# A change to a kernel

A Trainium2 kernel in raw Bass. Each change is traced through the code before it is run; then its result is given, and at the end why.

## The inputs

From the reference program:

~~~python
D_MODEL = 1024
BATCH = 1
SEQ = 1024
DEPTH = 2
DEC_BATCH = 1
DEC_SEQ = 32
PAST_LEN = 512
CHUNK = 64
N_MIXERS = 2
N_ATT = (DEPTH + N_MIXERS - 1) // N_MIXERS
N_REC = DEPTH // N_MIXERS
EPS = 1e-6
N_HEADS = 8
ATT_WIDTH = D_MODEL
HEAD_DIM = ATT_WIDTH // N_HEADS
N_KV_HEADS = 2
GROUP = N_HEADS // N_KV_HEADS
KV_WIDTH = N_KV_HEADS * HEAD_DIM
IDX_HEADS = 8
IDX_DIM = 128
MAX_SELECT = 256
QBLK = 128
ROPE_THETA = 10000.0
ATT_SCALE = HEAD_DIM ** -0.5
IDX_SCALE = (IDX_HEADS * IDX_DIM) ** -0.5
ATT_IN = 2 * ATT_WIDTH + 2 * KV_WIDTH + IDX_HEADS * IDX_DIM + IDX_DIM + IDX_HEADS
REC_HEADS = 8
REC_DK = 128
REC_DV = D_MODEL // REC_HEADS
REC_KW = REC_HEADS * REC_DK
REC_WIDTH = REC_HEADS * REC_DV
REC_IN = 2 * REC_KW + 2 * REC_WIDTH
kernel_name = 'dsa_hgrn2_streaming_step'
_drawn_inputs = setup_inputs
def setup_inputs(seed: int = 0) -> dict:
    key = jax.random.key(seed)
    ks = jax.random.split(key, 14)
    nrm = lambda kk, shape, scale: jax.random.normal(kk, shape, jnp.float32) * scale
    return {
        'x_prompt': nrm(ks[0], (BATCH, SEQ, D_MODEL), 1.0),
        'x_sample': nrm(ks[1], (DEC_BATCH, DEC_SEQ, D_MODEL), 1.0),
        'cache_k': nrm(ks[2], (N_ATT, DEC_BATCH, PAST_LEN, N_KV_HEADS, HEAD_DIM), 1.0),
        'cache_v': nrm(ks[3], (N_ATT, DEC_BATCH, PAST_LEN, N_KV_HEADS, HEAD_DIM), 1.0),
        'cache_kidx': nrm(ks[4], (N_ATT, DEC_BATCH, PAST_LEN, IDX_DIM), 1.0),
        'state_rec': nrm(ks[5], (N_REC, DEC_BATCH, REC_HEADS, REC_DK, REC_DV), 0.3),
        'norm_w': 1.0 + nrm(ks[6], (DEPTH, D_MODEL), 0.02),
        'final_norm_w': 1.0 + nrm(ks[7], (D_MODEL,), 0.02),
        'att_w_in': nrm(ks[8], (N_ATT, D_MODEL, ATT_IN), D_MODEL ** -0.5),
        'att_w_out': nrm(ks[9], (N_ATT, ATT_WIDTH, D_MODEL), ATT_WIDTH ** -0.5),
        'rec_w_in': nrm(ks[10], (N_REC, D_MODEL, REC_IN), D_MODEL ** -0.5),
        'rec_w_out': nrm(ks[11], (N_REC, REC_WIDTH, D_MODEL), REC_WIDTH ** -0.5),
        'rec_gnorm_w': 1.0 + nrm(ks[12], (N_REC, REC_HEADS, REC_DV), 0.02),
        'rec_lb_logits': nrm(ks[13], (N_REC, REC_KW), 0.5),
    }
def setup_inputs(seed=0):
    import zlib
    import numpy as np
    out = dict(_drawn_inputs(seed))
    spreads = {}
    factors = {'state_rec': 7.621, 'final_norm_w': 2.863, 'rec_gnorm_w': 5.538}
    for name, (base, spread) in spreads.items():
        noise = np.random.default_rng([zlib.crc32(name.encode()), seed]).standard_normal(out[name].shape)
        drawn = base * np.exp(spread * noise) if base else spread * noise
        out[name] = __import__('jax').numpy.asarray(drawn.astype(out[name].dtype))
    for name, factor in factors.items():
        out[name] = (out[name] * factor).astype(out[name].dtype)
    return out
~~~

## The kernel

This version passes the check below. Parts that the changes do not touch are left out, as marked.

~~~python
from contextlib import ExitStack
import numpy as np
import concourse.bass as bass
from concourse import mybir
ALU = mybir.AluOpType
ACT = mybir.ActivationFunctionType
AX = mybir.AxisListType
F32 = mybir.dt.float32
F32R = mybir.dt.float32r
BF16 = mybir.dt.bfloat16
U32 = mybir.dt.uint32
U8 = mybir.dt.uint8
# ... lines 13 to 15 left out
SEQ, DEC, PAST = 1024, 32, 512
# ... lines 17 to 21 left out
HEADS, KVH, GROUP, HD = 8, 2, 4, 128
# ... lines 23 to 34 left out
for _i in range(HEADS):
    TILES += [Q0 + P * _i, Z0 + P * _i]
RH, DK, DV = 8, 128, 128
REC_Q, REC_F, REC_V, REC_Z = range(4)
REC_TILES = [(_part, _head) for _head in range(RH) for _part in (REC_F, REC_Q, REC_V, REC_Z)]
# ... lines 40 to 42 left out
def rows(t):
    return DEC if t == SAMPLE else P
def span(t):
    return slice(t * P, t * P + rows(t))
def keys(t):
    return KEYS_S if t == SAMPLE else P * (t + 1)
class Space:
    def __init__(self, nc, start):
        self.nc, self.at = nc, start
# ... lines 52 to 57 left out
def build(nc, io):
    with ExitStack() as ctx:
        def sem(name):
            return ctx.enter_context(nc.semaphore(name))
# ... lines 62 to 70 left out
        S = dict(io=io, sem=sem, ps=ps, wide=wide, ident=ident, columns=columns, half=half, stats=stats,
                 lo_at=lo_at, third_at=third_at, rest_at=rest_at)
# ... lines 73 to 84 left out
        S["q_dram"] = nc.dram_tensor("q_rotated", (HEADS, HD, T), F32, kind="Internal").ap()
        S["h_dram"] = nc.dram_tensor("residual", (T, D), F32, kind="Internal").ap()
        S["g_dram"] = nc.dram_tensor("gated", (RH, DV, T), F32, kind="Internal").ap()
# ... lines 88 to 93 left out
        S["score"] = space("score", [P, sum(keys(t) for t in range(2, NT))])
        S["open"] = space("open_mask", [P, 3 * P])
        v_at = space.at - (3 * P + sum(keys(t) for t in range(2, NT)) - PAST // P * 384) * 4
# ... lines 97 to 102 left out
        S["q_first"] = Space(nc, space.at)("q_first", [P, 2, HEADS, P])
# ... lines 104 to 125 left out
def split_normed(dve, S, layer, bank, g, t, tr_ready, count, hi_done, lo_done, act_hi_done=None):
# ... lines 127 to 133 left out
    else:
        own = count if layer else t + 1
        dve.tensor_tensor(hi, x, w.unsqueeze(2).to_broadcast([P, 4, r]), ALU.mult).then_inc(hi_done, 1)
        dve.wait_ge(hi_done, own)
    for k in range(4):
        last = dve.scalar_tensor_tensor(S["hn_lo"][:, 4 * g + k, span(t)], x[:, k], w[:, k:k + 1],
                                        hi[:, k].bitcast(F32), ALU.mult, ALU.subtract)
# ... lines 141 to 150 left out
def out_weights_lo(engine, S, c):
    (ks, cols), n = weight_pieces()[c], c // 2
    engine.wait_ge(S["wo_hi_done"], c + 1)
    engine.tensor_tensor(S["wo_lo"][:, ks, cols], S["wo_raw"][:, ks, cols], S["wo_hi"][n][:, ks, :].bitcast(F32),
                         ALU.subtract).then_inc(S["wo_lo_done"], 1)
# ... lines 156 to 171 left out
def norm_stats_pool(pool, stats, half, t, squares_ready, count, pool_order, rstd_ready):
    r = rows(t)
    pool.wait_ge(squares_ready, count)
    pool.tensor_scalar(stats[0:r, 1, t:t + 1], stats[0:r, 0, t:t + 1], 1.0 / D, EPS, ALU.mult,
# ... lines 176 to 214 left out
def input_norm(nc, S):
    io, sem, ps, wide = S["io"], S["sem"], S["ps"], S["wide"]
# ... lines 217 to 300 left out
    def vector(dve):
        def scale(t):
# ... lines 303 to 306 left out
            dve.scalar_tensor_tensor(xn[0:r, t % 2, :], xin[0:r, t % 3, :], stats[0:r, 2, t:t + 1],
                                     norm_w[0:r], ALU.mult, ALU.mult).then_inc(xn_ready, 1)
# ... lines 309 to 355 left out
def attention_project(nc, S):
    io, sem, ps, wide, hn = S["io"], S["sem"], S["ps"], S["wide"], (S["hn_hi"], S["hn_lo"])
# ... lines 358 to 363 left out
    at, off = {}, 0
    for t in itiles:
        at[t] = off
        off += keys(t)
    units = []
    for c, col in enumerate(tiles):
        if col == K0 + P:
            for t in itiles:
                for piece in range((keys(t) + 511) // 512):
# ... lines 373 to 380 left out
    N = len(units)
    dves = [u[0] == "rope" for u in units]
    n_act = list(range(N + 1))
    n_dve = [sum(dves[:i]) for i in range(N + 1)]
    n_rope = [sum(u[0] in ("rope", "q") for u in units[:i]) for i in range(N + 1)]
    n_q = [sum(u[0] == "q" for u in units[:i]) for i in range(N + 1)]
    n_score = [sum(u[0] == "score" for u in units[:i]) for i in range(N + 1)]
    first_score = next(i for i, u in enumerate(units) if u[0] == "score")
    last_of_tile = {u[1]: i for i, u in enumerate(units) if u[0] != "score"}
    after = {}
# ... lines 391 to 409 left out
    act_read, dve_read = sem("act_read"), sem("dve_read")
    sin_done, cos_done, rope_done, ki_s_done = sem("sin_done"), sem("cos_done"), sem("rope_done"), sem("ki_s_done")
    scored, order = sem("scored"), sem("select_order")
# ... lines 413 to 425 left out
    if True:
        def sync(sp):
# ... lines 428 to 460 left out
            for stored_q in q_stored:
                sp.wait_ge(stored_q, 16 * n_q[N] // 2)
# ... lines 463 to 466 left out
        S["units_read"], S["ropes_read"], S["k_rows_out"] = (act_read, n_act[N]), (dve_read, n_dve[N]), k_out
        def tensor(pe):
# ... lines 469 to 486 left out
            for i, (kind, c, part, target) in enumerate(units):
# ... lines 488 to 491 left out
                if i >= 4:
                    if n_act[i - 3]:
                        pe.wait_ge(act_read, n_act[i - 3])
                    if n_dve[i - 3]:
                        pe.wait_ge(dve_read, n_dve[i - 3])
# ... lines 497 to 503 left out
                else:
                    t, n = target, keys(target)
# ... lines 506 to 514 left out
        def scalar(act):
# ... lines 516 to 525 left out
            def count_signs(step):
                act.wait_ge(proposed, step + 1)
                for i in SIGNED:
                    t = itiles[i]
                    act.activation(signs[0:rows(t), 0:keys(t)], score[0:rows(t), at[t]:at[t] + keys(t)], ACT.Sign,
# ... lines 531 to 534 left out
            for i, (kind, c, part, target) in enumerate(units):
# ... lines 536 to 554 left out
                else:
                    s, r, n = n_score[i], rows(target), keys(target)
# ... lines 557 to 568 left out
        def gpsimd(pool):
# ... lines 570 to 575 left out
            def add_sine():
                if pending:
# ... lines 578 to 580 left out
                    else:
                        pool.wait_ge(dve_read, n_dve[i + 1])
# ... lines 583 to 585 left out
            for i, (kind, c, part, target) in enumerate(units):
# ... lines 587 to 593 left out
                pool.tensor_tensor(swapped[:, r % 3, :], swapped[:, r % 3, :],
                                   sin[:, part * CW:(part + 1) * CW], ALU.mult).then_inc(sin_done, 1)
                if kind == "q":
                    pool.tensor_tensor(rotated(i), rotated(i), cos[:, part * CW:(part + 1) * CW],
                                       ALU.mult).then_inc(cos_done, 1)
# ... lines 599 to 608 left out
        def vector(dve):
            n_order = 0
            def step(instruction):
                nonlocal n_order
                n_order += 1
                instruction.then_inc(order, 1)
            def link(instruction):
                step(instruction)
                dve.wait_ge(order, n_order)
            def tile(i, t):
                return score[0:rows(t), at[t]:at[t] + keys(t)]
            def close(t):
                if t != SAMPLE:
                    step(dve.memset(score[0:BLK, at[t] + keys(t) - BLK:at[t] + keys(t)], FAR))
            def flat(j):
                return sel[:, j, :]
            def begin():
# ... lines 626 to 631 left out
                dve.wait_ge(order, n_order)
                for i, t in enumerate(itiles):
                    count(i, t, 0.0, ALU.is_ge, NI)
                dve.wait_ge(order, n_order)
            def turn():
                link(dve.tensor_tensor(flat(0), counts[:, NI:2 * NI], limits[:, 0, :], ALU.is_ge))
                step(dve.tensor_scalar(flat(1), flat(0), 2.0, -1.0, ALU.mult, ALU.add))
                link(dve.tensor_tensor(flat(2), flat(0), limits[:, 2, :], ALU.mult))
                link(dve.tensor_tensor(flat(2), flat(2), limits[:, 1, :], ALU.add))
                for i, t in enumerate(itiles):
                    step(dve.tensor_scalar(sel[:, 3, i:i + 1], flat(2)[:, i:i + 1], -2.0 if i in SIGNED else -1.0,
                                           keys(t) + 1.0, ALU.mult, ALU.add))
                for i, t in enumerate(itiles):
                    r = rows(t)
                    step(dve.tensor_scalar(tile(i, t), tile(i, t), sel[0:r, 1, i:i + 1], None, ALU.mult))
                dve.wait_ge(order, n_order)
                for t in itiles:
                    close(t)
                dve.wait_ge(order, n_order)
            def count(i, t, bound, op, first):
                r = rows(t)
                dve.wait_ge(order, n_order - (i > 0))
                step(dve.tensor_scalar(marks[0:r, i % 2, 0:keys(t)], tile(i, t), bound, 0.0, op, ALU.add,
                                       accum_out=counts[0:r, first + i:first + i + 1]))
            def search(n):
# ... lines 657 to 660 left out
                def decide():
                    dve.wait_ge(order, n_order)
# ... lines 663 to 670 left out
            def next_float():
                found, up = bits[:, BITS % 2, :], bits[:, (BITS + 1) % 2, :]
                link(dve.tensor_scalar(up, found, 0x7F800000, None, ALU.bitwise_and))
                link(dve.tensor_scalar(up.bitcast(F32), up.bitcast(F32), 2.0 ** -23, None, ALU.mult))
# ... lines 675 to 679 left out
                dve.wait_ge(order, n_order)
# ... lines 681 to 684 left out
                dve.wait_ge(order, n_order)
                link(dve.copy_predicated(found, bits[:, 2, :], up))
            dve.wait_ge(const_in, 48)
            work = [begin, turn]
            begun = False
            for i, (kind, c, part, target) in enumerate(units):
                if kind == "rope":
                    dve.wait_ge(act_read, n_act[i + 1])
                    dst = rotated(i)
                    dve.tensor_tensor(dst, ps[i % 4][:, 0:CW], cos[:, part * CW:(part + 1) * CW],
                                      ALU.mult).then_inc(dve_read, 1)
                elif kind == "score":
                    s, r, n, h = n_score[i], rows(target), keys(target), c
                    size = n if n <= 512 else n // 2
                    dst = score[0:r, at[target] + part * size:at[target] + (part + 1) * size]
                    if s == 0:
                        dve.wait_ge(v_read, NT)
                        dve.wait_ge(cache_tr, 3)
                    dve.wait_ge(act_read, n_act[i + 1])
                    if h == 0:
                        dve.tensor_scalar(dst, relu[0:r, s % 2, 0:size], wi[0:r, target, h:h + 1], None,
                                          ALU.mult).then_inc(scored, 1)
                    else:
                        dve.wait_ge(scored, s)
                        dve.scalar_tensor_tensor(dst, relu[0:r, s % 2, 0:size], wi[0:r, target, h:h + 1], dst,
                                                 ALU.mult, ALU.add).then_inc(scored, 1)
                if kind != "score" and n_score[i] == n_score[N]:
                    if not begun:
                        begun = True
                        dve.wait_ge(scored, n_score[i])
                    if kind == "rope" and work:
                        work.pop(0)()
            for n in range(BITS):
                search(n)
            next_float()
    return dict(sync=sync, tensor=tensor, scalar=scalar, gpsimd=gpsimd, vector=vector)
def attention(nc, S):
    sem, ps, wide, pT, q_dram = S["sem"], S["ps"], S["wide"], S["pT"], S["q_dram"]
    gT, kT, v, ident = S["gT"], S["kT"], S["v"], S["ident"]
    kTs, cv, score, opened = S["kTs"], S["cv"], S["score"], S["open"]
    items = [(t, h) for t in range(NT) for h in range(HEADS)]
    N, LAG, RING = len(items), 4, 5
    masks, off = {0: opened[:, 0:P], 1: opened[:, P:3 * P]}, 0
    for t in range(2, NT):
        masks[t] = score[0:rows(t), off:off + keys(t)]
        off += keys(t)
    def banks(i):
        n = (keys(items[i][0]) + P - 1) // P
        return [(a, min(4, n - a)) for a in range(0, n, 4)]
    first_bank = [sum(len(banks(j)) for j in range(i)) for i in range(N + 1)]
    def key_rows(t, j):
# ... lines 736 to 743 stand in the diff
    w_out = S["io"]["att_w_out"][0].rearrange("(k p) c -> p k c", p=P)
    space = Space(nc, S["lo_at"])
    probs = space("probs", [P, RING, SEQ])
    low = space("low", [P, 3, N])
    q_next = space("q_tile", [P, 2, HEADS, P])
    q_in_first = [sem("q_in_first0"), sem("q_in_first1")]
    def queries(t):
        return (S["q_first"] if t < 2 else q_next)[:, t % 2]
    def wait_queries(engine, t):
        if t < 2:
            engine.wait_ge(q_in_first[t], 16)
        else:
            engine.wait_ge(q_in[t % 2], 16 * (t // 2))
    if True:
        def sync(sp):
            for t in range(NT):
                if t == 2:
                    sp.wait_ge(logits_ready, 1)
                elif t >= 4:
                    sp.wait_ge(logits_ready, HEADS * (t - 1))
                sp.dma_start(queries(t)[:, :, 0:rows(t)],
                             q_dram[:, :, span(t)].rearrange("h p t -> p h t")).then_inc(
                                 q_in_first[t] if t < 2 else q_in[t % 2], 16)
                if t == 3:
                    sp.wait_ge(logits_ready, 2 * HEADS)
                    for ks, cols in weight_pieces():
                        sp.dma_start(S["wo_raw"][:, ks, cols], w_out[:, ks, cols]).then_inc(wo_in, 16)
            S["rows_stored"](sp)
            sp.wait_ge(S["v_stored"], 32)
            sp.wait_ge(wo_in, 64)
        def gpsimd(pool):
            pool.tensor_copy(kTs[:, :, PAST:], kT[:, :, SEQ:T]).then_inc(keys_done, 1)
            for c in range(2):
                out_weights_lo(pool, S, c)
        def tensor(pe):
            def multiply(i):
                t, h = items[i]
                n = keys(t)
                if t == SAMPLE:
                    pe.wait_ge(keys_done, 1)
                if i >= 2:
                    pe.wait_ge(logits_read, i - 1)
                if h == 0:
                    wait_queries(pe, t)
                src = kTs if t == SAMPLE else kT
                for a in range(0, n, 512):
                    e = min(n, a + 512)
                    last = pe.matmul(logits[0:rows(t), i % 2, a:e], queries(t)[:, h, 0:rows(t)],
                                     src[:, h // GROUP, a:e], start=True, stop=True)
                last.then_inc(logits_ready, 1)
            def transpose(i):
                t, h = items[i]
                r = rows(t)
                pe.wait_ge(probs_ready, i + 1)
                for u, (a, n) in enumerate(banks(i), first_bank[i]):
                    if u >= 2:
                        pe.wait_ge(pT_out, u - 1)
                    for j in range(a, a + n):
                        kr = key_rows(t, j)
                        last = pe.transpose(ps[u % 2][0:kr, (j - a) * P:(j - a) * P + r],
                                            probs[0:r, i % RING, j * P:j * P + kr], ident[0:r, 0:r])
                    last.then_inc(pT_ready, 1)
            def mix(g, quarter):
                t, h = items[4 * g]
                kv, r = h // GROUP, rows(t)
                if quarter == 0:
                    pe.wait_ge(pT_out, first_bank[4 * g + 4])
                    if g >= 2:
                        pe.wait_ge(gated, g - 1)
                n = (keys(t) + P - 1) // P
                for j in range((n * quarter + 3) // 4, (n * (quarter + 1) + 3) // 4):
                    kr = key_rows(t, j)
                    src = cv[:, j] if t == SAMPLE and j < PAST // P else v[0:kr, SAMPLE if t == SAMPLE else j]
                    last = pe.matmul(ps[2 + g % 2][:, 0:4 * r].rearrange("p (g q) -> p g q", g=4),
                                     src[:, kv * HD:(kv + 1) * HD], pT[0:kr, g % 2, j, :, 0:r],
                                     start=j == 0, stop=j == n - 1)
                    if j == n - 1:
                        last.then_inc(mixed, 1)
            pe.wait_ge(S["k_rows_out"], NT)
            pe.wait_ge(S["cache_out"], 3)
            for i in range(N + LAG + 4):
                if i == LAG:
                    pe.wait_ge(*S["units_read"])
                    pe.wait_ge(*S["ropes_read"])
                if i < N:
                    multiply(i)
                if 0 <= i - LAG < N:
                    transpose(i - LAG)
                if i >= LAG + 4:
                    mix((i - LAG - 4) // 4, (i - LAG) % 4)
        def vector(dve):
            n_order = 0
            def link(instruction):
                nonlocal n_order
                n_order += 1
                instruction.then_inc(order, 1)
                dve.wait_ge(order, n_order)
            def marking(t):
                i, r, n, x = t - 2, rows(t), keys(t), masks[t]
                sign, bound, left = (sel[0:r, j, i:i + 1] for j in (1, 3, 4))
                above, on, rank = marks[0:r, 0, 0:n], marks[0:r, 1, 0:n], ranks[0:r, 0:n]
                def start():
                    link(dve.tensor_tensor(bound, bits[0:r, 1, i:i + 1].bitcast(F32), sign, ALU.mult))
                    link(dve.tensor_scalar(x, x, sign, None, ALU.mult))
                    if t != SAMPLE:
                        link(dve.memset(x[0:BLK, n - BLK:n], FAR))
                return [
                    start,
                    lambda: link(dve.tensor_scalar(above, x, bound, 0.0, ALU.is_gt, ALU.add,
                                                   accum_out=counts[0:r, i:i + 1])),
                    lambda: link(dve.tensor_scalar(on, x, bound, None, ALU.is_equal)),
                    lambda: link(dve.tensor_tensor(left, limits[0:r, 0, i:i + 1], counts[0:r, i:i + 1], ALU.subtract)),
                    lambda: link(dve.tensor_tensor_scan(rank, on, on, 0.0, ALU.add, ALU.max)),
                    lambda: link(dve.scalar_tensor_tensor(rank, rank, left, on, ALU.is_le, ALU.mult)),
                    lambda: link(dve.scalar_tensor_tensor(rank, rank, 1.0, above, ALU.subtract, ALU.add)),
                    lambda: link(dve.tensor_scalar(x, rank, OFF, None, ALU.mult)),
                ]
            def shift(i):
                t, h = items[i]
                r, n = rows(t), keys(t)
                dve.wait_ge(logits_ready, i + 1)
                if i >= RING:
                    dve.wait_ge(pT_ready, first_bank[i - RING + 1])
# ... lines 867 to 880 stand in the diff
                dve.tensor_tensor(gT[:, h:h + 4, span(t)],
                                  ps[2 + g % 2][:, 0:4 * rows(t)].rearrange("p (g q) -> p g q", g=4),
                                  gT[:, h:h + 4, span(t)], ALU.mult).then_inc(gated, 1)
            dve.wait_ge(S["open_done"], 3)
            dve.wait_ge(*S["units_read"])
            S["rows_stored"](dve)
            for i in range(N + 12):
                if i < N:
                    t, h = items[i]
                    if h == 0 and 2 <= t + 1 < NT:
                        steps = marking(t + 1)
                    shift(i)
# ... lines 893 to 899 stand in the diff
            for i in range(N + LAG):
                if i < N:
                    t, h = items[i]
                    r, n = rows(t), keys(t)
                    act.wait_ge(logits_read, i + 1)
                    act.activation(probs[0:r, i % RING, 0:n], probs[0:r, i % RING, 0:n], ACT.Exp, scale=-1.0,
                                   bias=low[0:r, 0, i:i + 1], accum_out=low[0:r, 1, i:i + 1]).then_inc(exp_done, 1)
                if i >= LAG:
                    t, h = items[i - LAG]
                    g = (i - LAG) // 4
                    if g >= 2 and h % 4 == 0:
                        act.wait_ge(mixed, g - 1)
                    for u, (a, m) in enumerate(banks(i - LAG), first_bank[i - LAG]):
                        kr = key_rows(t, a)
                        act.wait_ge(pT_ready, u + 1)
                        act.copy(pT[0:kr, g % 2, a:a + m, h % 4, 0:rows(t)],
                                 ps[u % 2][0:kr, :].rearrange("p (j q) -> p j q", j=4)[:, 0:m, 0:rows(t)]
                                 ).then_inc(pT_out, 1)
                if i in (6 * HEADS, 7 * HEADS):
                    act.wait_ge(wo_in, 64)
                    out_weights_hi(act, S, i // HEADS - 6)
    return dict(sync=sync, tensor=tensor, scalar=scalar, gpsimd=gpsimd, vector=vector)
def out_and_recur(nc, S):
    first, later = attention_out(nc, S), recurrence(nc, S)
    with nc.Block() as block:
        @block.sync
        def _(sp):
            first["sync"](sp)
            later["sync"](sp)
        @block.tensor
        def _(pe):
            first["tensor"](pe)
            later["tensor"](pe)
        @block.scalar
        def _(act):
            first["scalar"](act)
            later["scalar"](act)
        @block.gpsimd
        def _(pool):
            first["gpsimd"](pool)
            later["gpsimd"](pool)
        @block.vector
        def _(dve):
            first["vector"](dve)
            later["vector"](dve)
def attention_out(nc, S):
    io, sem, ps, wide = S["io"], S["sem"], S["ps"], S["wide"]
    stats, half, gT, ident = S["stats"], S["half"], S["gT"], S["ident"]
    w_lo_done, x_in = S["wo_lo_done"], [sem("x2_in0"), sem("x2_in1")]
    g_hi_done, g_lo_done, shifted = sem("g_hi_done"), sem("g_lo_done"), sem("sample_rows")
    out_ready, h_ready, squares_ready = sem("out_ready"), sem("h_ready"), sem("sq1")
    mean_ready, rstd_ready, hn_scaled = sem("mean1"), sem("rstd1"), sem("hn_scaled")
# ... lines 952 to 954 left out
    space.at = S["wo_at"] + KT * D * 4
# ... lines 956 to 965 left out
    if True:
# ... lines 967 to 1001 left out
        def vector(dve):
# ... lines 1003 to 1010 left out
            for c in range(2, 4):
                out_weights_lo(dve, S, c)
            for t in range(NT):
# ... lines 1014 to 1033 left out
                dve.tensor_scalar(hn[0:r, :], h[0:r, t % 2, :], stats[0:r, 2, t:t + 1], None,
                                  ALU.mult).then_inc(hn_scaled, 1)
# ... lines 1036 to 1073 left out
    part, head = REC_TILES[c]
# ... lines 1075 to 1084 left out
def recurrence(nc, S):
    io, sem, ps, wide, hn = S["io"], S["sem"], S["ps"], S["wide"], (S["hn_hi"], S["hn_lo"])
    g_dram, ident, columns, half = S["g_dram"], S["ident"], S["columns"], S["half"]
    SLOTS = REC_SLOTS
    PER_HEAD = 12
    products, at = [], {}
    def plan(kind, head, g, level=None):
        at[kind, head, g, level] = len(products)
# ... lines 1093 to 1097 left out
    for p in range(RH):
        for g in range(3):
            plan("v_T", p, g)
        if p:
            for g in range(3):
                plan("out_T", p - 1, g)
        for g in range(3):
            plan("k_T", p, g)
# ... lines 1106 to 1112 left out
    for g in range(3):
        plan("out_T", RH - 1, g)
    by_act = [u[0] in ("k_T", "v_T", "out") for u in products]
    n_act = [sum(by_act[:i]) for i in range(len(products) + 1)]
    n_dve = [i - n for i, n in enumerate(n_act)]
    def states_done(head):
        return n_dve[at["state", head, 2, None] + 1]
# ... lines 1120 to 1126 left out
    STORED = RH - 2
    const_in, lb_exp, lb_done = sem("rec_const_in"), sem("lb_exp"), sem("lb_done")
    acc_ready, acc_read = sem("racc_ready"), sem("racc_read")
    product_ready, act_read, dve_read = sem("product_ready"), sem("pact_read"), sem("pdve_read")
    diff_ready, exp_done = sem("diff_ready"), sem("decay_done")
# ... lines 1132 to 1136 left out
    order = sem("rec_order")
# ... lines 1138 to 1149 left out
    kbT = space("k_to_end_rows", [P, NT, DK])
# ... lines 1151 to 1161 left out
    bound = space("bound", [P, 6, RH])
# ... lines 1163 to 1178 left out
    if True:
        def sync(sp):
# ... lines 1181 to 1189 left out
            sp.wait_ge(acc_ready, RH * PER_HEAD)
# ... lines 1191 to 1195 left out
        def tensor(pe):
            def project(i):
                c, part = divmod(i, 3)
                if i >= 4:
                    pe.wait_ge(acc_read, i - 3)
                elif i >= 2:
                    pe.wait_ge(S["out_read"], 2 * SAMPLE - 3 + i)
                else:
                    pe.wait_ge(S["sample_read"], i + 1)
                if i < 3:
                    pe.wait_ge(S["hn_lo1"], 2 * (((part + 1) * CW + P - 1) // P))
                if part == 0:
                    pe.wait_ge(lo_done, c + 1)
                last = product(pe, ps[i % 4][:, 0:CW], [lambda n, x=x: x[:, c % SLOTS, n, :] for x in w],
                               [lambda n, x=x: x[:, n, part * CW:(part + 1) * CW] for x in hn])
                last.then_inc(acc_ready, 1)
            def multiply(kind, head, g, level=None):
                i = at[kind, head, g, level]
                if i >= 4:
                    if n_act[i - 3]:
                        pe.wait_ge(act_read, n_act[i - 3])
                    if n_dve[i - 3]:
                        pe.wait_ge(dve_read, n_dve[i - 3])
                tokens, cs, r = group(g)
                slot = head % 2
                for j, c in enumerate(range(cs.start, cs.stop)):
                    out = wide[0:r, i % 4, j * P:(j + 1) * P]
                    at_c = slice(c * P, c * P + r)
                    if kind == "k_T":
                        if j == 0 and g == 0:
                            pe.wait_ge(k_scaled, 8 * head + 1)
                        last = pe.transpose(out, kb[:, at_c], ident[:])
                    elif kind == "v_T":
                        if j == 0 and g == 0:
                            pe.wait_ge(acc_read, head * PER_HEAD + 9)
                        last = pe.transpose(out, vT[:, at_c], ident[:])
                    elif kind == "state":
                        if j == 0:
                            pe.wait_ge(act_read, n_act[max(at["k_T", head, g, None], at["v_T", head, g, None]) + 1])
                        last = pe.matmul(wide[:, i % 4, j * P:(j + 1) * P], kbT[0:r, c, :], v[0:r, slot, c, :],
                                         start=True, stop=True)
                    elif kind == "pairs":
                        if j == 0:
                            pe.wait_ge(q_scaled, 8 * head + 2 + level)
                            pe.wait_ge(k_scaled, 8 * head + 2 + level)
                        left, right = (k[:, slot, at_c], q[:, slot, at_c]) if level == LEVELS else (
                            levels[:, level, at_c], levels[:, level, at_c])
                        last = pe.matmul(out[:, 0:r], left, right, start=True, stop=True)
                    elif kind == "out":
                        if j == 0 and g == 0:
                            pe.wait_ge(q_scaled, 8 * head + 1)
                            pe.wait_ge(dve_read, states_done(head))
                        if j == 0:
                            pe.wait_ge(dve_read, n_dve[at["pairs", head, g, LEVELS - 1] + 1])
                        last = pe.matmul(out, pairs[0:r, c, 0:r], v[0:r, slot, c, :], start=True, stop=c == 0)
                        if c:
                            state = s0[:, slot, :] if g == 2 else states[:, c - 1, :]
                            last = pe.matmul(out, qb[:, at_c], state, start=False, stop=True)
                    else:
                        if j == 0 and g == 0:
                            pe.wait_ge(out_done, 2 * (head + 1))
                        last = pe.transpose(wide[:, i % 4, j * P:j * P + r], o[0:r, c, :], ident[0:r, 0:r])
                last.then_inc(product_ready, 1)
            project(0)
            project(1)
            S["turn_sample"](pe)
            project(2)
            for p in range(RH):
# ... lines 1264 to 1280 stand in the diff
                for level in [LEVELS] + list(range(LEVELS)):
                    for g in pair_groups(level):
                        multiply("pairs", p, g, level)
                for g in range(3):
                    multiply("out", p, g)
            for g in range(3):
                multiply("out_T", RH - 1, g)
        def scalar(act):
            def read_projection(i):
                head, j = divmod(i, PER_HEAD)
                slot, (part, third) = head % 2, divmod(j, 3)
                function = (ACT.Sigmoid, ACT.Silu, ACT.Copy, ACT.Silu)[part]
                dst = (k[:, slot], q[:, slot], vT, zT[:, slot])[part]
                act.wait_ge(acc_ready, i + 1)
                act.activation(dst[:, third * CW:(third + 1) * CW], ps[i % 4][:, 0:CW], function).then_inc(acc_read, 1)
            def read_product(kind, head, g, dst):
                i = at[kind, head, g, None]
                tokens, cs, r = group(g)
                n = cs.stop - cs.start
                act.wait_ge(product_ready, i + 1)
                src = wide[0:r, i % 4, :].rearrange("p (c x) -> p c x", x=P)[:, 0:n]
                act.copy(dst[0:r, cs, :], src).then_inc(act_read, 1)
            act.wait_ge(lb_done, 1)
            act.activation(bound[:, 1, :], bound[:, 0, :], ACT.Exp).then_inc(lb_exp, 1)
            def forget_gate(head):
# ... lines 1306 to 1312 stand in the diff
            def decay(head, j):
                x = qb[:] if j == 0 else kb[:] if j == 1 else (
                    levels[:, j - 2, 0:SEQ if j - 2 < LEVELS and P >> (j - 1) >= DEC else T])
                act.wait_ge(diff_ready, 9 * head + 1 + j)
                act.activation(x, b[:, 0:T] if j == 0 else x, ACT.Exp).then_inc(exp_done, 1)
            def split(c):
                if SLOTS <= c < len(REC_TILES):
                    rec_weights_hi(act, S, c)
            def final_weights_hi(c):
                ks, cols = weight_pieces()[c]
                act.wait_ge(wf_in[c], 16)
                act.copy(S["wf_hi"][:, ks, cols], S["wf_raw"][:, ks, cols]).then_inc(wf_hi_done, 1)
            forget_gate(0)
            split(SLOTS)
            for p in range(RH):
                u = p * PER_HEAD
                if p >= 2:
                    act.wait_ge(q_scaled, 8 * (p - 1))
                for j in range(3, 6):
                    read_projection(u + j)
                split(4 * p + 1 + SLOTS)
                for j in range(5):
                    decay(p, j)
                if p:
                    act.wait_ge(product_ready, at["v_T", p - 1, 2, None] + 1)
                if p == 0:
                    wait_h_stored(act)
                for j in range(6, 9):
                    read_projection(u + j)
# ... lines 1342 to 1360 stand in the diff
                    read_product("out", p, g, o)
            final_weights_hi(3)
        def gpsimd(pool):
            def split(c):
                if SLOTS <= c < len(REC_TILES):
                    rec_weights_lo(pool, S, c)
            def keep(head):
                pool.wait_ge(g_ready, head + 1)
                pool.tensor_scalar(k[:, head % 2, :], k[:, head % 2, :], -1.0, 1.0, ALU.mult, ALU.add).then_inc(k_ready, 1)
            def store_gated(head):
                pool.wait_ge(dve_read, n_dve[at["out_T", head, 2, None] + 1])
                pool.dma_start(g_dram[head], gT[:]).then_inc(g_stored, 16)
            keep(0)
            split(SLOTS)
            for head in range(RH):
                slot = head % 2
                if head >= 2:
                    pool.wait_ge(product_ready, at["out", head - 2, 2, None] + 1)
                    pool.wait_ge(dve_read, states_done(head - 2))
                pool.dma_start(s0[:, slot, :], io["state_rec"][0, 0, head]).then_inc(s0_in[slot], 16)
                split(4 * head + 1 + SLOTS)
                pool.wait_ge(k_ready, head + 1)
                pool.wait_ge(exp_done, 9 * head + 2)
                pool.tensor_tensor(kb[:], kb[:], k[:, slot, :], ALU.mult).then_inc(k_scaled, 1)
                for level in range(LEVELS):
                    if level == 3:
                        split(4 * head + 2 + SLOTS)
                    m = P >> (level + 1)
                    x = level_view(levels[:, level], m)[:, :, 0, :]
                    pool.wait_ge(exp_done, 9 * head + 3 + level)
                    pool.tensor_tensor(x, x, level_view(k[:, slot], m)[:, :, 0, :],
                                       ALU.mult).then_inc(k_scaled, 1)
                pool.wait_ge(exp_done, 9 * head + 9)
                pool.wait_ge(k_scaled, 8 * head + 7)
                x = level_view(k[:, slot], 1)[:, :, 1, :]
                pool.tensor_tensor(x, x, level_view(levels[:, LEVELS], 1)[:, :, 0, :],
                                   ALU.mult).then_inc(k_scaled, 1)
                split(4 * head + 3 + SLOTS)
                if 1 <= head <= STORED:
                    store_gated(head - 1)
                if head + 1 < RH:
                    keep(head + 1)
                    split(4 * head + 4 + SLOTS)
                else:
                    for c in range(2):
                        final_weights_lo(pool, c)
                for c in range(2):
                    cs, r = ((slice(0, SAMPLE), P), (slice(SAMPLE, NT), DEC))[c]
                    pool.wait_ge(act_read, n_act[at["out", head, 1 + c, None] + 1])
                    pool.tensor_tensor(squares[0:r, cs], o[0:r, cs], o[0:r, cs], ALU.mult).then_inc(squares_done, 1)
                pool.wait_ge(sums_done, 2 * head + 2)
                pool.tensor_scalar(sums[:, 1, :], sums[:, 0, :], 1.0 / DV, EPS, ALU.mult, ALU.add).then_inc(mean_done, 1)
# ... lines 1413 to 1415 left out
                pool.wait_ge(dve_read, states_done(head))
# ... lines 1417 to 1419 left out
            for stored in state_stored:
                pool.wait_ge(stored, 32 * (RH // 2))
        def vector(dve):
            n_order = 0
            def link(instruction):
                nonlocal n_order
                n_order += 1
                instruction.then_inc(order, 1)
                dve.wait_ge(order, n_order)
# ... lines 1429 to 1434 left out
            link(dve.reciprocal(bound[:, 2, :], bound[:, 1, :]))
            link(dve.tensor_tensor(bound[:, 3, :], bound[:, 1, :], bound[:, 2, :], ALU.mult))
            link(dve.tensor_tensor(bound[:, 4, :], bound[:, 3, :], bound[:, 3, :], ALU.subtract))
            link(dve.tensor_scalar(bound[:, 5, :], bound[:, 4, :], -1.0, 1.0, ALU.mult, ALU.add))
            dve.wait_ge(const_in, 32)
            link(dve.tensor_copy(masks[:].rearrange("p l t -> p (l t)"), wide_masks))
            def gate_out(head):
                if head >= STORED:
                    dve.wait_ge(acc_ready, RH * PER_HEAD)
                for g in range(3):
                    i = at["out_T", head, g, None]
# ... lines 1446 to 1449 left out
                    dve.scalar_tensor_tensor(gT[:, tokens] if head < STORED else S["gT"][:, head, tokens],
                                             wide[:, i % 4, 0:(cs.stop - cs.start) * r], columns[:, 3, head:head + 1],
                                             zT[:, head % 2, tokens], ALU.mult, ALU.mult).then_inc(dve_read, 1)
            def differences(head):
# ... lines 1454 to 1457 left out
                dve.tensor_tensor_scan(b[:, 0:T], reset[:], logs[:], 0.0, ALU.mult, ALU.add).then_inc(diff_ready, 1)
# ... lines 1459 to 1477 left out
            def scale_queries(head):
                slot = head % 2
                dve.wait_ge(exp_done, 9 * head + 1)
                link(dve.tensor_copy(decay_end[:, 0:SAMPLE], qb[:, P - 1:SEQ:P]))
                link(dve.tensor_copy(decay_end[:, SAMPLE:NT], qb[:, T - 1:T]))
                dve.tensor_tensor(qb[:], qb[:], q[:, slot, :], ALU.mult).then_inc(q_scaled, 1)
                for level in range(LEVELS):
                    m = P >> (level + 1)
                    x = level_view(levels[:, level], m)[:, :, 1, :]
                    dve.wait_ge(exp_done, 9 * head + 3 + level)
                    dve.tensor_tensor(x, x, level_view(q[:, slot], m)[:, :, 1, :], ALU.mult).then_inc(q_scaled, 1)
                dve.wait_ge(exp_done, 9 * head + 9)
                dve.wait_ge(q_scaled, 8 * head + 7)
                x = level_view(q[:, slot], 1)[:, :, 1, :]
                dve.tensor_tensor(x, x, level_view(levels[:, LEVELS], 1)[:, :, 1, :], ALU.mult).then_inc(q_scaled, 1)
            def forget(head):
                dve.wait_ge(acc_read, head * PER_HEAD + 3)
                dve.tensor_scalar(k[:, head % 2, :], k[:, head % 2, :], bound[:, 5, head:head + 1], bound[:, 4, head:head + 1], ALU.mult,
# ... lines 1496 to 1498 left out
            def carry(head):
# ... lines 1500 to 1504 left out
                for g in range(3):
# ... lines 1506 to 1508 left out
                    for j, c in enumerate(range(cs.start, cs.stop)):
# ... lines 1510 to 1519 left out
                        last = dve.scalar_tensor_tensor(new, old, decay_end[:, c:c + 1], part, ALU.mult, ALU.add)
                        if c == cs.stop - 1:
                            last.then_inc(dve_read, 1)
                            dve.wait_ge(dve_read, n_dve[i + 1])
                        else:
                            link(last)
            def select_pairs(head):
                for g in range(3):
# ... lines 1528 to 1532 left out
                    dve.tensor_tensor(pairs[0:r, cs, 0:r], part, twos[0:r, 0:r].unsqueeze(1).to_broadcast([r, n, r]),
                                      ALU.mult).then_inc(dve_read, 1)
                before = {g: at["pairs", head, g, LEVELS] for g in range(3)}
                for level in range(LEVELS):
                    for g in pair_groups(level):
# ... lines 1538 to 1546 left out
                        dve.wait_ge(dve_read, n_dve[before[g] + 1])
                        dve.copy_predicated(dst, mask.unsqueeze(1).to_broadcast([r, n, blocks, m]), part).then_inc(dve_read, 1)
# ... lines 1549 to 1554 left out
            def norm(head):
                dve.wait_ge(rstd_done, head + 1)
                for c, (cs, r) in enumerate(sets):
                    n = cs.stop - cs.start
                    x = o[0:r, cs]
                    dve.tensor_tensor(x, x, sums[0:r, 2, cs].unsqueeze(2).to_broadcast([r, n, DV]),
                                      ALU.mult).then_inc(out_done, 1)
            forget(0)
            for p in range(RH):
# ... lines 1564 to 1567 left out
                if p + 1 < RH:
# ... lines 1569 to 1572 left out
            norm_sums(RH - 1)
            norm(RH - 1)
            final_weights_lo(dve, 3)
            gate_out(RH - 1)
    return dict(sync=sync, tensor=tensor, scalar=scalar, gpsimd=gpsimd, vector=vector)
def final_out(nc, S):
    io, sem, ps = S["io"], S["sem"], S["ps"]
# ... lines 1580 to 1593 left out
    with nc.Block() as block:
# ... lines 1595 to 1618 left out
        def _(dve):
# ... lines 1620 to 1624 left out
            for t in range(NT):
# ... lines 1626 to 1644 left out
                dve.scalar_tensor_tensor(y[0:r, t % 2, :], h[0:r, t % 2, :], stats[0:r, 2, t:t + 1], fw[0:r, :],
                                         ALU.mult, ALU.mult).then_inc(y_ready, 1)
# ... lines 1647 to 1675 left out
OUTPUTS = [("y_prompt", (1, SEQ, D)), ("y_sample", (1, DEC, D)), ("k_prompt", (1, 1, SEQ, KVH, HD)),
           ("v_prompt", (1, 1, SEQ, KVH, HD)), ("kidx_prompt", (1, 1, SEQ, 128)),
           ("state_rec_prompt", (1, 1, RH, DK, DV)), ("k_sample", (1, 1, DEC, KVH, HD)),
           ("v_sample", (1, 1, DEC, KVH, HD)), ("kidx_sample", (1, 1, DEC, 128)),
           ("state_rec_sample", (1, 1, RH, DK, DV))]
# ... lines 1681 to 1699 left out
def kernel(**inputs):
# ... lines 1701 to 1706 left out
    for name, a in given.items():
# ... lines 1708 to 1714 left out
~~~

## The check

Each version is built for the chip and then run in the instruction-level simulator with its race detector on. The run must end, and the outputs must be finite and agree with the reference within bounds. A version can fail by a data race, a semaphore race, a deadlock, NaN or inf, wrong values, a read of memory that it has not written, or a refusal by the build. The simulator fills memory that was never written with NaN and refuses most reads of bytes that still belong to an earlier tile.

## Change 1, to the kernel above

~~~diff
--- before.py
+++ after.py
@@ -736,8 +736,8 @@
         return DEC if t == SAMPLE and j == PAST // P else P
     keys_done = sem("sample_keys_done")
     logits_ready, logits_read, exp_done = sem("logits_ready"), sem("logits_read"), sem("exp_done")
-    inv_done, probs_ready, pT_ready, pT_out = sem("inv_done"), sem("probs_ready"), sem("pT_ready"), sem("pT_out")
-    mixed, gated, order = sem("mixed"), sem("gated"), sem("mark_order")
+    probs_ready, pT_ready, pT_out = sem("probs_ready"), sem("pT_ready"), sem("pT_out")
+    mixed, gated, order, inv_done = sem("mixed"), sem("gated"), sem("mark_order"), sem("inv_done")
     counts, limits, sel, bits, marks, ranks = (S[n] for n in ("counts", "limits", "sel", "bits", "marks", "ranks"))
     logits = wide[:].rearrange("p (s b) c -> p s (b c)", s=2)
     q_in, wo_in = [sem("q_in0"), sem("q_in1")], sem("wo_in")
@@ -867,14 +867,6 @@
                 dve.tensor_tensor_reduce(out=probs[0:r, i % RING, 0:n], in0=logits[0:r, i % 2, 0:n],
                                          in1=masks[t], scale=-ATT_SCALE, scalar=3.0e38, op0=ALU.add,
                                          op1=ALU.min, accum_out=low[0:r, 0, i:i + 1]).then_inc(logits_read, 1)
-            def divide(i):
-                t, h = items[i]
-                r, n = rows(t), keys(t)
-                dve.wait_ge(exp_done, i + 1)
-                dve.reciprocal(low[0:r, 2, i:i + 1], low[0:r, 1, i:i + 1]).then_inc(inv_done, 1)
-                dve.wait_ge(inv_done, i + 1)
-                dve.tensor_scalar(probs[0:r, i % RING, 0:n], probs[0:r, i % RING, 0:n], low[0:r, 2, i:i + 1], None,
-                                  ALU.mult).then_inc(probs_ready, 1)
             def gate(g):
                 t, h = items[4 * g]
                 dve.wait_ge(mixed, g + 1)
@@ -893,7 +885,11 @@
                     if 2 <= t + 1 < NT:
                         steps.pop(0)()
                 if 2 <= i <= N + 1:
-                    divide(i - 2)
+                    t, h = items[i - 2]
+                    dve.wait_ge(exp_done, i - 1)
+                    dve.reciprocal(low[0:rows(t), 2, i - 2:i - 1], low[0:rows(t), 1, i - 2:i - 1]).then_inc(inv_done, 1)
+                if i in (6 * HEADS + 4, 7 * HEADS + 4):
+                    out_weights_lo(dve, S, i // HEADS - 6)
                 if i >= 12 and i % 4 == 0:
                     gate((i - 12) // 4)
         def scalar(act):
@@ -1264,17 +1260,20 @@
                 u = p * PER_HEAD
                 for j in range(3, 9):
                     project(u + j)
+                project(u + 9)
                 for g in range(3):
                     multiply("v_T", p, g)
-                for j in range(9, 12):
+                for j in range(10, 12):
                     project(u + j)
                 if p:
                     for g in range(3):
                         multiply("out_T", p - 1, g)
+                if p + 1 < RH:
+                    project(u + PER_HEAD)
                 for g in range(3):
                     multiply("k_T", p, g)
                 if p + 1 < RH:
-                    for j in range(3):
+                    for j in range(1, 3):
                         project(u + PER_HEAD + j)
                 for g in range(3):
                     multiply("state", p, g)
@@ -1306,7 +1305,11 @@
                 if head >= 2:
                     act.wait_ge(product_ready, at["pairs", head - 2, 1, LEVELS] + 1)
                     act.wait_ge(k_scaled, 8 * (head - 1))
-                for j in range(3):
+                read_projection(head * PER_HEAD)
+                if head:
+                    for g in range(3):
+                        read_product("k_T", head - 1, g, kbT)
+                for j in range(1, 3):
                     read_projection(head * PER_HEAD + j)
                 act.wait_ge(g_ready, head + 1)
                 act.activation(logs[:], logs[:], ACT.Ln).then_inc(log_done, 1)
@@ -1342,19 +1345,20 @@
                 split(4 * p + 2 + SLOTS)
                 for j in range(5, 9):
                     decay(p, j)
+                if p >= 2:
+                    act.wait_ge(dve_read, n_dve[at["out_T", p - 2, 2, None] + 1])
+                read_projection(u + 9)
                 for g in range(3):
                     read_product("v_T", p, g, v[:, p % 2])
-                if p >= 2:
-                    act.wait_ge(dve_read, n_dve[at["out_T", p - 2, 2, None] + 1])
-                for j in range(9, 12):
+                for j in range(10, 12):
                     read_projection(u + j)
                 split(4 * p + 3 + SLOTS)
-                for g in range(3):
-                    read_product("k_T", p, g, kbT)
                 if p + 1 < RH:
                     forget_gate(p + 1)
                     split(4 * p + 4 + SLOTS)
                 else:
+                    for g in range(3):
+                        read_product("k_T", p, g, kbT)
                     for c in range(3):
                         final_weights_hi(c)
                 for g in range(3):
~~~

### Trace

1. The diff, hunk by hunk.
- Hunk 1 (attention, semaphores): `inv_done` moves from one assignment line to the next. The same set of semaphores is created; `probs_ready` is still declared.
- Hunk 2 (attention, vector): `divide(i)` is deleted. It held a wait on `exp_done`, the reciprocal into `low[:, 2, i]`, a wait on `inv_done`, and the scaling of `probs[:, i % RING]` with `.then_inc(probs_ready, 1)`.
- Hunk 3 (attention, vector loop): the call `divide(i - 2)` becomes an inline wait on `exp_done` and a reciprocal incrementing `inv_done`. At `i` = 52 and 60, `out_weights_lo(dve, S, i // HEADS - 6)` is added; it touches `wo_lo`, `wo_raw`, `wo_hi`, `wo_hi_done`, `wo_lo_done`.
- Hunk 4 (recurrence, tensor): `project(u + 9)` moves before the `v_T` products; `project(u + PER_HEAD)` moves before the `k_T` products. Touches `ps[i % 4]`, `acc_ready`, `acc_read`, `lo_done`.
- Hunk 5 (recurrence, scalar `forget_gate`): the `k_T` reads of head `head - 1` into `kbT` move in after the first projection read.
- Hunk 6 (recurrence, scalar loop): the `dve_read` wait and `read_projection(u + 9)` move before the `v_T` reads; the `k_T` reads stay in the loop for the last head only.

2. Hunk 1. `sem` creates each name once before and once after. Only the creation order differs, and all uses go by name. Nothing to follow here.

3. Hunks 2 and 3, what went with `divide`. The removed block had two waits, `exp_done >= i + 1` and `inv_done >= i + 1`, and two increments, `inv_done` and `probs_ready`. The inline code runs for loop `i` = 2..N+1 with item `i - 2`. At `i` = 2 it waits `exp_done >= 1` and writes `low[0:128, 2, 0:1]` from `low[0:128, 1, 0:1]`. ScalarE's `activation(... accum_out=low[0:r, 1, i:i + 1]).then_inc(exp_done, 1)` for item 0 writes that column, so the read is ordered. With SEQ 1024 and P 128 there are 8 prompt tiles and the sample tile, so NT = 9 and N = 72. At `i` = 73 the wait is `exp_done >= 72`, equal to the 72 activations. The reciprocal matches the old one, and `inv_done` now has no waiter.

4. Question: who increments `probs_ready` after the change? The semaphore is a local name of `attention` and is not stored in `S`. The function's five engine bodies are printed in full, counting the diff lines.
- `sync` increments `q_in_first`, `q_in`, `wo_in`.
- `gpsimd` increments `keys_done` and, through `out_weights_lo`, `wo_lo_done`.
- `tensor` increments `logits_ready`, `pT_ready`, `mixed`.
- `scalar` increments `exp_done`, `pT_out`, and calls `out_weights_hi(act, S, ...)`, which receives only `S`.
- `vector` increments `order`, `logits_read`, `inv_done`, `gated`, and now `wo_lo_done`.
The deleted `tensor_scalar(...).then_inc(probs_ready, 1)` was the only increment. The semaphore stays at 0.

5. The waiter. `transpose(i)` begins with `pe.wait_ge(probs_ready, i + 1)`. TensorE's loop by hand:
- `i` = 0, 1: `multiply(0)`, `multiply(1)` into `logits` slots 0 and 1; `logits_ready` reaches 2.
- `i` = 2, 3: waits `logits_read >= 1`, `>= 2`, met by `shift(0)`, `shift(1)`; `logits_ready` reaches 4.
- `i` = 4 = LAG: waits on `units_read` and `ropes_read`, then `multiply(4)` (`logits_ready` = 5), then `transpose(0)` waits `probs_ready >= 1`.
That wait is never met. TensorE stops there on every schedule.

6. The other engines after that.
- VectorE runs `shift(0)`..`shift(4)` with the reciprocals of items 0..2. `shift(5)` waits `logits_ready >= 6`, which needs `multiply(5)`, behind the stuck transpose. It stops at loop trip 5.
- ScalarE runs the exponentials of items 0..4. At `i` = 4 it waits `pT_ready >= 1` for the first copy; no transpose has run. It stops.
- SyncE passes `logits_ready >= 1` at `t` = 2, loads `t` = 3, then waits `logits_ready >= 16`. It stops.
- GpSimd copies `kTs`, then `out_weights_lo(pool, S, 0)` waits `wo_hi_done >= 1`. ScalarE calls `out_weights_hi` only at `i` = 48 and 56. It stops.
All five queues are held.

7. Question: does a race come before the stall? In trips 0..4 the accesses are those of the passing version minus the scaling of `probs`. The reciprocal reads `low[:, 1, i - 2]` after `exp_done`. Its output `low[:, 2, ·]` has no reader. `shift(i)` writes `probs` slots 0..4, each read by ScalarE only after `logits_read >= i + 1`; no slot is reused before trip 5. The old `inv_done` wait guarded only the deleted scaling. The `exp_done` wait at each trip closes the single new read.

8. The added `out_weights_lo(dve, S, ...)`. At `i` = 52 it has `c` = 0, at `i` = 60 `c` = 1. GpSimd still runs `for c in range(2): out_weights_lo(pool, S, c)`. Both engines would write the same `wo_lo[:, ks, cols]` after only `wo_hi_done >= c + 1`, with nothing between them: a write-write race. `wo_lo_done` would also gain two extra increments from a second engine, so later counted waits could be met by different increments. VectorE stops at trip 5, so trips 52 and 60 are never run.

9. Hunks 4 to 6. Projection indices still rise in order on both TensorE and ScalarE: u+3..u+9, u+10, u+11, u+12, u+13, u+14. `acc_ready` and `acc_read` counts therefore keep their meaning. For p = 0, `project(9)` waits `acc_read >= 6` and writes `ps[1]`; ScalarE reads it before the `v_T` copies, which TensorE issues next, so no cycle forms. `project(12)` waits `acc_read >= 9` and `lo_done >= 5`; its position relative to ScalarE's `split` calls depends on `SLOTS`, whose value is left out. The `act_read` order stays `v_T`, `k_T`, `out` per head, since the `k_T` reads of head p run inside `forget_gate(p + 1)`, before the `out` reads of p. This matches `n_act`. The last head reads `k_T` in the `else` branch. These phases follow attention on every engine and are not reached.

10. Weighing. The wait `pe.wait_ge(probs_ready, 1)` in `transpose(0)` has no increment anywhere after hunk 2. It is certain on every schedule and is met at TensorE's fifth loop trip of attention. The double write of `wo_lo` with its extra `wo_lo_done` increments, and the missing normalisation of `probs`, lie behind that point. The forecast is a deadlock in the attention phase, with TensorE held on `probs_ready` and the other four engines held behind it.

Verdict before the run: it deadlocks (chance of passing: 1 in 100).

### Result

The version deadlocked.

~~~text
DeadlockException: Deadlock detected!
simulate(): machine quiescent with 31 timeline(s) still parked — deadlock:
  core 0 I-276: parked on SemWait { wait: SyncWait { sync_type: semaphore, id: 158, ant_name: Some("logits_ready"), wait_mode: sem_ge_imm, wait_value: Some(16), wait_reg: None }, receive_overhead_ns: 0 }
  core 0 I-3122: parked on SemWait { wait: SyncWait { sync_type: semaphore, id: 161, ant_name: Some("probs_ready"), wait_mode: sem_ge_imm, wait_value: Some(1), wait_reg: None }, receive_overhead_ns: 29 }
  core 0 I-4888: parked on SemWait { wait: SyncWait { sync_type: semaphore, id: 162, ant_name: Some("pT_ready"), wait_mode: sem_ge_imm, wait_value: Some(1), wait_reg: None }, receive_overhead_ns: 8 }
[cut]
~~~

## Trying a fix

Step 4 found it: the deleted scaling held the only increment of `probs_ready`, so I-3122 stays parked on >= 1. I-276 wants `logits_ready` >= 16 and the third line wants `pT_ready` >= 1, both behind it. Step 8's doubled `out_weights_lo` is mended too: GpSimd takes the scaling and leaves those splits to VectorE.

~~~diff
--- before.py
+++ after.py
@@ -774,6 +774,9 @@
         def gpsimd(pool):
             pool.tensor_copy(kTs[:, :, PAST:], kT[:, :, SEQ:T]).then_inc(keys_done, 1)
-            for c in range(2):
-                out_weights_lo(pool, S, c)
+            for i, (t, h) in enumerate(items):
+                r, n = rows(t), keys(t)
+                pool.wait_ge(inv_done, i + 1)
+                pool.tensor_scalar(probs[0:r, i % RING, 0:n], probs[0:r, i % RING, 0:n], low[0:r, 2, i:i + 1], None,
+                                   ALU.mult).then_inc(probs_ready, 1)
         def tensor(pe):
             def multiply(i):
~~~

GpSimd makes 72 increments of `probs_ready`, each after the matching `inv_done`, which follows `exp_done`. Slot reuse stays guarded: `shift` waits for `pT_ready`, and that transpose waits for the scaling. VectorE's trips 52 and 60 wait for ScalarE's trips 48 and 56, which need nothing later from VectorE. `wo_lo` then has one writer per piece. The remaining risk is the reordered recurrence with its left-out `SLOTS` and weight splits, and left-out uses of the memory; it looks moderate to small. Chance of passing: 88 in 100.

The patched version passed the check.

The run confirms the patch and, together with it, the reordered recurrence; it was not run on a chip, and no run tested a hunk alone. The patch cures the fault: the scaling of `probs` is back, on GpSimd, and each of the two `wo_lo` pieces has VectorE as its one writer. It gives up no part of the change. The forecast's doubt about the left-out `SLOTS` did not show up as a failure.

## Why change 1 failed

The rule that decides comes from the code: `transpose(i)` opens with a wait for `i + 1` increments of a semaphore, so the work that signals it has to stand on some engine. Before the change, VectorE's own scaling in `divide` supplied that count.

A chip would hang too: the Trainium skill's "Debugging Trainium Hangs" names unsatisfiable semaphore waits as a cause of kernel hangs.

The trace in hindsight. Steps 4 and 5 decided it: the list of increments per engine and TensorE's trip `i` = 4. The printed waits also bear out step 6 for SyncE and ScalarE; its VectorE and GpSimd stops are not among the printed lines. Step 3's NT = 9 and P = 128, step 6's reliance on `out_weights_hi` as what raises `wo_hi_done`, which the patch's argument on VectorE's trips 52 and 60 shares, and step 9's `SLOTS` rest on left-out lines. Step 8's double write of `wo_lo` was not reached; the patched version lacks it, since GpSimd's loop is gone. Step 9's open doubt on `project(12)` is settled for the simulator only: the patched version keeps that reordering.

To carry over. When a block is deleted or moved between engines in raw Bass, list each `then_inc` it carried and confirm that every remaining `wait_ge` on that semaphore still has an incrementer that reaches the waited count.
